# A change to a kernel

A Trainium2 kernel in raw Bass. Each change is traced through the code before it is run; then its result is given, and at the end why.

## The inputs

From the reference program:

~~~python
D_MODEL = 1024
BATCH = 1
SEQ = 256
DEPTH = 2
N_MIXERS = 2
N_META = 16
D_FF = 2816
CONV_WIDTH = 3
HEAD_DIM = 64
V_DIM = 2 * HEAD_DIM
N_HEADS = D_MODEL // (2 * HEAD_DIM)
ROT_DIM = HEAD_DIM // 4
ROPE_THETA = 500000.0
Q_BLOCK = 128
FRONT_PAD = Q_BLOCK - N_META
N_CONV_LAYERS = (DEPTH + N_MIXERS - 1) // N_MIXERS
N_ATTN_LAYERS = DEPTH // N_MIXERS
NORM_EPS = 1e-6
SUBLN_EPS = 1e-5
NEG_INF = -1e30
HGRN_HEADS = 4
HGRN_KEY = 128
HGRN_VAL = 128
HGRN_KW = HGRN_HEADS * HGRN_KEY
HGRN_VW = HGRN_HEADS * HGRN_VAL
HGRN_CHUNK = 64
POOL_WINDOWS = (2, 4, 8, 16)
POOL_GROUP = 128
POOL_WIDTH = POOL_GROUP * len(POOL_WINDOWS)
FOX_HEADS = 16
FOX_HEAD_DIM = 64
FOX_WIDTH = FOX_HEADS * FOX_HEAD_DIM
FOX_BLOCK = 128
EVEN_IN = 2 * HGRN_KW + 2 * HGRN_VW + 2 * POOL_WIDTH
EVEN_MIX = HGRN_VW + POOL_WIDTH
ODD_IN = 4 * FOX_WIDTH + FOX_HEADS
N_EVEN = (DEPTH + 1) // 2
N_ODD = DEPTH // 2
EPS = 1e-6
_drawn_inputs = setup_inputs
def setup_inputs(seed=0):
    out = dict(first_inputs(seed))
    for name, value in second_inputs(seed + 1).items():
        if name != "x":
            out[name + "_2"] = value
    return out
def setup_inputs(seed=0):
    import zlib
    import numpy as np
    out = dict(_drawn_inputs(seed))
    spreads = {}
    factors = {'attn_subln_g': 4.893,
     'ln_ffn2': 3.231,
     'norm_g_2': 5.641,
     'ada_b_2': 5.787,
     'hgrn_lb_2': 8.0,
     'hgrn_onorm_g_2': 8.0,
     'pool_scale_2': 8.0,
     'fox_b_f_2': 4.202,
     'fox_qnorm_g_2': 8.0,
     'fox_knorm_g_2': 8.0}
    for name, (base, spread) in spreads.items():
        noise = np.random.default_rng([zlib.crc32(name.encode()), seed]).standard_normal(out[name].shape)
        drawn = base * np.exp(spread * noise) if base else spread * noise
        out[name] = __import__('jax').numpy.asarray(drawn.astype(out[name].dtype))
    for name, factor in factors.items():
        out[name] = (out[name] * factor).astype(out[name].dtype)
    return out
~~~

## The kernel

This version passes the check below. Parts that the changes do not touch are left out, as marked.

~~~python
import numpy as np
import concourse.bass as bass
from concourse import mybir
from contextlib import ExitStack
F32 = mybir.dt.float32
F32R = mybir.dt.float32r
I32 = mybir.dt.int32
BF16 = mybir.dt.bfloat16
ALU = mybir.AluOpType
ACT = mybir.ActivationFunctionType
AX = mybir.AxisListType
P = 128
D = 1024
DC = D // P
META = 16
SEQ = 256
T = META + SEQ
# ... lines 18 to 22 left out
HEADS = 8
LEVELS = 7
LAMBDA_INIT = 0.8 - 0.6 * float(np.exp(-0.3))
# ... lines 26 to 32 left out
for _name, _n in STAGES:
    FIRST_QUAD[_name] = _q
# ... lines 35 to 37 left out
    return stage.startswith("dn")
def unit_base(stage):
    at = 0
    for name, n in STAGES:
        if name == stage:
            return at
        if wide(name) == wide(stage):
            at += SLOTS * n
    return at
REAL = ("aout", "resa", "pre3", "gu3", "dn3", "res3", "pree", "ein", "preo", "oin")
def toks(phase):
    return slice(META, T) if phase in REAL else slice(0, T)
def width(phase):
    return SEQ if phase in REAL else T
def stage_after(stage):
    names = [n for n, _ in STAGES]
    i = names.index(stage) + 1
    return names[i] if i < len(names) else None
PARAMS, _n = {}, 0
for _name, _count in [("ln_ffn1", 32), ("ln_mix", 32), ("ln_ffn2", 32), ("conv_w", 24), ("subln_g", 1),
                      ("lam", 4), ("c", 8), ("norm_g", 16), ("ada_b", 48), ("hgrn_lb", 12), ("onorm_g", 4),
                      ("pool_scale", 4), ("qnorm_g", 1), ("knorm_g", 1), ("b_f", 1)]:
    PARAMS[_name] = (_n, _count)
# ... lines 61 to 67 stand in the diff
class Steps:
    def __init__(self, sem):
        self.sem, self.total, self.phases, self.now = sem, 0, {}, {}
    def phase(self, name, steps, times=1):
        self.phases[name] = (self.total, steps, times)
        self.total += len(steps) * times
    def at(self, phase, step, i=0):
        base, steps, _ = self.phases[phase]
        return base + len(steps) * i + steps.index(step) + 1
    def step(self, phase, step):
        _, steps, _ = self.phases[phase]
        k = self.now.get(phase, 0)
        assert steps[k % len(steps)] == step, (phase, step, steps[k % len(steps)])
        self.now[phase] = k + 1
        return self.sem
def build(nc, w8, w11, ada_w, params_in, consts_in, masks_in, pool_w, bands_in, fl_w, x_in, out):
    ctx = ExitStack()
    with ctx:
        def sb(name, shape, dt=F32):
            return ctx.enter_context(nc.sbuf_tensor(name, shape, dt))
        def sem(name):
            return ctx.enter_context(nc.semaphore(name))
        raw = sb("raw", [P, SLOTS, W11])
# ... lines 91 to 98 left out
        arena = sb("arena", [P, 32 * T])
        f = arena[:, 24 * T:32 * T].rearrange("p (c t) -> p c t", c=DC)
# ... lines 101 to 106 left out
        sq8 = arena[:, 0:8 * T].rearrange("p (c t) -> p c t", c=DC)
        ada_sum = arena[:, 8 * T:8 * T + 12 * P].rearrange("p (i n) -> p i n", i=12)
        u_t = arena[:, 20 * T:22 * T].rearrange("p (a t) -> p a t", a=2)
        r_x = f[:, 0, :]
        def part(at, n=T):
            return arena[:, at * T:at * T + n]
        q_raw, k_raw, v_t = ([part(first + i) for i in range(2)] for first in (8, 10, 12))
        q_rot, k_rot = ([part(first + i) for i in range(2)] for first in (14, 16))
        q_x, k_x, cos_r, sin_r = (part(at) for at in (18, 19, 20, 21))
        probs = part(0, 2 * (T + P + META)).rearrange("p (c k) -> p c k", c=2)
        at1, at2, atm, head_out = part(4, SEQ), arena[:, 4 * T + SEQ:4 * T + SEQ + P], part(6, SEQ), part(7, SEQ)
        ident_b, causal_b = (arena[:, 22 * T + i * 64:22 * T + i * 64 + 64].bitcast(BF16) for i in range(2))
        KA = P + META
# ... lines 120 to 137 left out
        mod = sb("mod", [P, 2, 3, DC])
# ... lines 139 to 144 left out
        vn = sb("vn", [P, 3, P])
        small = sb("small", [P, 32])
        flat_work = work[:, :, :].rearrange("p a b -> p (a b)")
        band0 = flat_work[:, 0:4 * (P + META)].rearrange("p (g t) -> p g t", g=4)
        band1 = flat_work[:, 4 * (P + META):4 * T].rearrange("p (g t) -> p g t", g=4)
        hg = [arena[:, i * SEQ:(i + 1) * SEQ] for i in range(32)]
        HG_BANK = (0, 1, 2, 3, 6, 7, 0, 1, 2, 3, 6, 7, 2, 3, 6, 7)
        HG_PLACE = (4, 5, 6, 7, 0, 1, 2, 3, 12, 13, 14, 15, 20, 21, 22, 23)
        HG_CHUNKS = (4, 5, 6, 7, 0, 1, 2, 3)
        PAIRS, GATES = 8, 8
        k_all = arena[:, 0:16 * SEQ].rearrange("p (j e t) -> p j e t", j=PAIRS, e=2)
        gates = arena[:, 16 * SEQ:24 * SEQ]
        fox_in = [arena[:, (24 + i) * SEQ:(25 + i) * SEQ] for i in range(6)]
        probs2 = arena[:, 30 * SEQ:33 * SEQ].rearrange("p (e k) -> p e k", e=2)
        ident_c, causal_c = (arena[:, 33 * SEQ + i * 64:33 * SEQ + i * 64 + 64].bitcast(BF16) for i in range(2))
        probs_t = ada_raw[:, :, :].rearrange("p a b -> p (a b)")[:, 0:6 * P].rearrange("p (e k) -> p e k", e=2)
        def fox_bank(u):
            return bank[{2: 7, 3: 3}.get(u, u % 2)]
        def fox_unit(u):
            if u < GATES:
                return gates[:, u * SEQ:(u + 1) * SEQ]
            j, kind = divmod(u - GATES, 3)
            return fox_in[2 * kind + j % 2]
        pool_a = ada_raw[:, :, :].rearrange("p a b -> p (a b)").rearrange("p (g t) -> p g t", g=4)
        pool_b = work[:, :, 0:SEQ]
        bank = [ctx.enter_context(nc.psum_tensor(f"bank{i}", [P, 512], F32)) for i in range(8)]
        STAT, ADA = bank[4], bank[5]
# ... lines 172 to 178 stand in the diff
        def par(name, i=0, n=1):
            a = PARAMS[name][0] + i
            return prm[:, a:a + n]
        def con(name):
            a, n = CONSTS[name]
            return cst[:, a:a + n]
        ident = con("ident")
        CH = [str(c) for c in range(DC)]
        def lagged(first, second, n=DC):
            out_ = []
            for c in range(n + 1):
                if c < n:
                    out_.append((first, c))
                if c:
                    out_.append((second, c - 1))
            return out_
        def names(pairs):
            return [a + str(c) for a, c in pairs]
        pool.phase("setup", ["ones", "eps6", "eps5", "one", "q_half", "one0", "one1"])
        vec.phase("setup", ["lam", "half0", "half1", "half2", "half3", "subg", "gq", "lbm", "lb0", "lb1", "lb2",
                            "lbs", "lbt", "lbr", "lbq", "lbn", "lamd", "laml"])
        act.phase("setup", ["cond", "lame", "lbe"])
# ... lines 201 to 241 left out
        def gu_step(steps, g, step, i):
            if isinstance(i, int) and i == 0:
                first = g + "q" if steps is vec or step == "am" else g + "r"
                return steps.at(first, step)
# ... lines 246 to 248 left out
        vec.phase("mod0", ["mod"])
# ... lines 250 to 259 left out
        vec.phase("mod1", ["mod"])
        declare_ffn(2)
        declare_enter("prea")
        vec.phase("mod2", ["mod"])
        act.phase("first", ["q", "k"])
        pool.phase("prea", ["tr0", "tr1", "tr2"])
        UNITS = SLOTS * QUADS["ain"]
        PERIODS = range(HEADS + 3)
        def head(h):
            return 0 <= h < HEADS
        vec.phase("att", ["ib", "cb", "cr", "sr"])
        for p in PERIODS:
            if head(p - 3):
                vec.phase(f"lo{p - 3}", ["lo"])
            if head(p - 2):
                vec.phase(f"soft{p - 2}", ["r", "l", "bA", "aA", "bB", "aB"])
            if head(p - 1):
                vec.phase(f"rope{p - 1}", ["qc", "kc", "qx", "kx", "qs", "ks"])
            if head(p):
                vec.phase(f"v{p}", ["v"])
            if head(p - 1):
                vec.phase(f"max{p - 1}", ["mA0", "mB0", "mA1", "mB1", "n"])
            if head(p - 2):
                vec.phase(f"full{p - 2}", ["full"])
        for p in PERIODS:
            if head(p) and p:
                act.phase(f"q{p}", ["q"])
            if p == 1:
                act.phase("preas", ["ln", "r"])
            if head(p - 3):
                act.phase(f"hi{p - 3}", ["hi"])
            if head(p) and p:
                act.phase(f"k{p}", ["k"])
            if head(p - 2):
                act.phase(f"at{p - 2}", ["atm", "at1", "at2"])
                act.phase(f"osq{p - 2}", ["osq"])
            if head(p - 1):
                act.phase(f"vn{p - 1}", ["vn", "vm"])
            if head(p - 2):
# ... lines 299 to 309 stand in the diff
            if head(p - 1):
                pe.phase(f"s{p - 1}", ["s0", "s1", "vt"])
            if head(p - 2):
                pe.phase(f"oss{p - 2}", ["oss"])
        declare_out1("aout", "resa")
        declare_enter("pre3")
        declare_ffn(3)
        vec.phase("mod3", ["mod"])
        vec.phase("res3", ["t0", "h0", "t1", "h1", "t2", "h2", "t4", "h4", "t6", "h6"])
        def declare_pre(n):
            act.phase(n, names([("sq", c) for c in range(DC)]) + ["ln", "r"] + names([("hi", c) for c in range(DC)]))
            pe.phase(n, names([("ss", c) for c in range(DC)]))
            vec.phase(n, ["gs"] + names(lagged("t", "lo")))
        declare_pre("pree")
        act.phase("hg", [f"e{v}" for v in range(16)]
                  + ["s2", "eu0", "eu1", "po0", "ei0", "po1", "sq0", "hi4", "hi5", "ei1", "hi6", "hi7"])
        act.phase("hn0", ["ln", "r"])
        act.phase("hg2", ["sq1", "hi0", "hi1"])
        act.phase("hn1", ["ln", "r"])
        act.phase("hg3", ["hi2", "hi3"])
        HG_VEC = [f"{a}{h}" for h in range(4) for a in ("fg", "key", "fm")] + [f"q{h}" for h in range(4)] + ["dg0", "dg1"]
        for i in range(LEVELS):
            HG_VEC += ([f"cp{i - 1}"] if i else []) + [f"qp{i}", f"kp{i}"] + ([f"tp{i}"] if i < LEVELS - 1 else [])
# ... lines 333 to 355 left out
        for p in FOX_PERIODS:
# ... lines 357 to 373 left out
            if pair(p - 1):
                act.phase(f"fv{p - 1}", ["vn"])
# ... lines 376 to 403 left out
        GAIN = {"pre0": ("ln_ffn1", 0), "res0": ("half", 0), "prec": ("ln_mix", 0), "resc": ("ln_mix", 8),
                "pre1": ("ln_ffn2", 0), "res1": ("half", 1), "pre2": ("ln_ffn1", 16), "res2": ("half", 2),
                "prea": ("ln_mix", 16), "resa": ("ln_mix", 24), "pre3": ("ln_ffn2", 16), "res3": ("half", 3)}
        def gain(phase, c):
            name, first = GAIN[phase]
            return half_g[:, first, c:c + 1] if name == "half" else par(name, first + c)
# ... lines 410 to 424 left out
        def _(sp):
# ... lines 426 to 467 left out
            sp.dma_start(out[:, 0:4, :], h[:, 0:4, META:T]).then_inc(out_done, 16)
            for s in range(SLOTS):
                sp.wait_ge(vec.sem, vec.at("oout", f"h{s}", 1))
                sp.dma_start(out[:, 4 + s, :], h[:, 4 + s, META:T]).then_inc(out_done, 16)
            sp.wait_ge(out_done, 16 * 5)
        @block.scalar
        def _(sc):
# ... lines 475 to 509 left out
            def enter(phase, stage):
# ... lines 511 to 519 left out
                for s in range(SLOTS):
                    if stage == "ain" and s == 3:
                        sc.wait_ge(unit_done, SLOTS * FIRST_QUAD["ain"] + 2)
                        sc.activation(q_raw[0], bank[4][:, 0:T], ACT.Copy).then_inc(act.step("first", "q"), 1)
                        sc.activation(k_raw[0], bank[6][:, 0:T], ACT.Copy).then_inc(act.step("first", "k"), 1)
# ... lines 525 to 528 left out
            def pre(phase, ready):
# ... lines 530 to 535 left out
                for c in range(DC):
                    sc.wait_ge(vec.sem, vec.at(phase, f"t{c}"))
                    sc.activation(x_hi[:, c, 0:n], xt[:, c % 2, 0:n], ACT.Identity, bias=mod[:, l, 0, c:c + 1]
# ... lines 539 to 544 left out
            def ffn(k):
# ... lines 546 to 574 left out
                first = GAIN[f"res{k}"][1]
                def dn_quad(i):
                    q = FIRST_QUAD[d] + i
                    for p in range(2):
# ... lines 579 to 584 left out
                        sc.activation(f[:, bass.ds(o, 1), 0:n].rearrange("p a t -> p (a t)"), bank[2 * p][:, 0:n],
                                      ACT.Copy, scale=half_g[:, first, bass.ds(o, 1)]).then_inc(act.step(d, f"f{p}"), 1)
# ... lines 587 to 590 left out
            def evacuate(stage, n, t0=0):
                def quad(i):
                    q = FIRST_QUAD[stage] + i
                    for s in range(SLOTS):
                        sc.wait_ge(unit_done, SLOTS * q + s + 1)
                        sc.activation(arena[:, bass.ds((SLOTS * i + s) * n, n)], bank[s][:, t0:t0 + n], ACT.Copy
# ... lines 597 to 642 left out
            def conv_upper(c):
                sc.wait_ge(vec.sem, vec.at("cin0" if c == 0 else f"cin{3 * c + 2}", f"full{c}"))
                sc.activation(a_hi[:, c, :], arena[:, (3 * c + 1) * T:(3 * c + 2) * T], ACT.Copy).then_inc(act.step("conv", f"hi{c}"), 1)
# ... lines 646 to 661 left out
            def raw_q(h):
                att_done(3 * h)
                sc.activation(q_raw[h % 2], (bank[3] if h == 1 else bank[3 * h % 2])[:, 0:T], ACT.Copy
                              ).then_inc(act.step(f"q{h}", "q"), 1)
            def raw_k(h):
                att_done(3 * h + 1)
                sc.activation(k_raw[h % 2], bank[(3 * h + 1) % 2][:, 0:T], ACT.Copy).then_inc(act.step(f"k{h}", "k"), 1)
            def attn_t(h):
                sc.wait_ge(pe.sem, pe.at(f"tr{h}", "tr"))
                sc.activation(atm[0:META, :], bank[7][0:META, 0:SEQ], ACT.Copy).then_inc(act.step(f"at{h}", "atm"), 1)
# ... lines 672 to 676 left out
            def values(h):
                sc.wait_ge(pe.sem, pe.at(f"s{h}", "vt"))
                sc.activation(vn[:, 0:2, :].rearrange("p a v -> p (a v)"), bank[5][:, 0:2 * P], ACT.Copy
                              ).then_inc(act.step(f"vn{h}", "vn"), 1)
                sc.activation(vn[0:META, 2, :], bank[5][0:META, 2 * P:3 * P], ACT.Copy).then_inc(act.step(f"vn{h}", "vm"), 1)
# ... lines 682 to 693 left out
            def upper_out(h):
                sc.wait_ge(vec.sem, vec.at(f"full{h}", "full"))
                sc.activation(a_hi[:, h, META:T], head_out, ACT.Copy).then_inc(act.step(f"hi{h}", "hi"), 1)
            for p in PERIODS:
                u = 3 * p
                if head(p) and p:
# ... lines 700 to 703 left out
                if head(p - 3):
                    upper_out(p - 3)
                if head(p) and p:
                    raw_k(p)
                    att_split(u + 1)
                if head(p - 2):
                    attn_t(p - 2)
                if head(p):
                    att_split(u + 2)
                if head(p - 2):
                    out_square(p - 2)
                if head(p - 1):
                    values(p - 1)
                if head(p - 2):
                    out_norm(p - 2)
                if head(p - 1):
# ... lines 720 to 748 left out
            def hg_tokens(name, j, at, src, v):
                hg_done(v)
                sc.activation(arena[:, (at + 2 * j) * SEQ:(at + 2 * j + 2) * SEQ], src[:, :], ACT.Copy
# ... lines 752 to 814 left out
            def fox_values(j):
# ... lines 816 to 818 left out
                sc.activation(vn[:, 0:2, :].rearrange("p a v -> p (a v)"), bank[2][:, 0:2 * P], ACT.Copy
                              ).then_inc(act.step(f"fv{j}", "vn"), 1)
# ... lines 821 to 870 left out
        def _(ve):
# ... lines 872 to 892 left out
            def pre(phase):
                ts, n = toks(phase), width(phase)
                l = {"pree": 0, "preo": 1}[phase]
                ve.scalar_tensor_tensor(gs[:, l, :], mod[:, l, 1, :], 1.0, par("norm_g", 8 * l, 8), ALU.add, ALU.mult
# ... lines 897 to 899 left out
                for what, c in lagged("t", "lo"):
# ... lines 901 to 905 left out
                    else:
                        ve.wait_ge(act.sem, act.at(phase, f"hi{c}"))
                        ve.scalar_tensor_tensor(x_lo[:, c, 0:n], xt[:, c % 2, 0:n], mod[:, l, 0, c:c + 1],
# ... lines 909 to 936 left out
            def add_mod(k):
                ve.wait_ge(pe.sem, pe.at(f"dn{k}", "ada"))
                flat = mod[:, :, :, :].rearrange("p l a c -> p (l a c)")
                ve.tensor_tensor(flat[:, 12 * k:12 * k + 12], ADA[:, 0:12], par("ada_b", 12 * k, 12), ALU.add
                                 ).then_inc(vec.step(f"mod{k}", "mod"), 1)
# ... lines 942 to 1006 left out
            def add_halves(stage):
                def quad(i):
                    q = FIRST_QUAD[stage] + i
                    for s in range(SLOTS):
                        part = arena[:, bass.ds((SLOTS * i + s) * SEQ, SEQ)]
# ... lines 1012 to 1022 left out
            for k, (name, first) in enumerate([("ln_ffn1", 8), ("ln_ffn2", 8), ("ln_ffn1", 24), ("ln_ffn2", 24)]):
                ve.tensor_scalar(half_g[:, k, :], par(name, first, 8), 0.5, None, ALU.mult
# ... lines 1025 to 1056 left out
            def scaled(phase, step, u, src):
                ve.tensor_tensor(arena[:, u * T:(u + 1) * T], src[:, 0:T], r_x[:, :], ALU.mult).then_inc(vec.step(phase, step), 1)
            def conv_chunk(phase, c):
                c_, x_, b_ = (arena[:, (3 * c + i) * T:(3 * c + i + 1) * T] for i in range(3))
# ... lines 1061 to 1070 left out
            def conv_lower(phase, c):
                ve.wait_ge(act.sem, act.at("conv", f"hi{c}"))
                ve.tensor_tensor(a_lo[:, c, :], arena[:, (3 * c + 1) * T:(3 * c + 2) * T], a_hi[:, c, :].bitcast(F32),
# ... lines 1074 to 1088 left out
                split_next("cin", u // SLOTS, u % SLOTS)
                if u % 3 == 2:
                    conv_lower(f"cin{u}", u // 3)
            evac_out1("cout")
            enter("resc", "pre1", "gu1")
            ffn(1)
            enter("res1", "pre2", "gu2")
            add_mod(1)
            ffn(2)
            enter("res2", "prea", "ain")
            add_mod(2)
            for s in range(SLOTS):
                split_lo("ain", 1, s)
            ve.wait_ge(tables_in, 80)
            ve.tensor_copy(ident_b[:, :], ident).then_inc(vec.step("att", "ib"), 1)
            ve.tensor_copy(causal_b[:, :], con("causal")).then_inc(vec.step("att", "cb"), 1)
            ve.wait_ge(act.sem, act.at("preas", "r"))
            ve.tensor_tensor(cos_r, con("cos"), r_x[:, :], ALU.mult).then_inc(vec.step("att", "cr"), 1)
            ve.tensor_tensor(sin_r, con("sin"), r_x[:, :], ALU.mult).then_inc(vec.step("att", "sr"), 1)
            own("att", "sr")
            def att_split(u):
                if u >= SLOTS:
# ... lines 1111 to 1123 stand in the diff
                ve.tensor_tensor(k_rot[b], k_rot[b], k_x, ALU.add).then_inc(vec.step(f"rope{h}", "ks"), 1)
            def value(h):
                ve.wait_ge(unit_done, SLOTS * FIRST_QUAD["ain"] + 3 * h + 3)
                ve.tensor_tensor(v_t[h % 2], (bank[(3 * h + 2) % 2] if h else bank[7])[:, 0:T], r_x[:, :], ALU.mult
                                 ).then_inc(vec.step(f"v{h}", "v"), 1)
            def maxima(h):
                for c in range(2):
                    ve.wait_ge(pe.sem, pe.at(f"s{h}", f"s{c}"))
                    for b, (at, n) in enumerate(((0, KA), (KA, T))):
                        i = 2 * c + b
                        ve.reduce_max(small[:, i:i + 1], bank[(4, 6)[c]][:, at:at + n], AX.X
                                      ).then_inc(vec.step(f"max{h}", "AB"[b].join(["m", str(c)])), 1)
                own(f"max{h}", "mB1")
                ve.tensor_scalar(small[:, 8:12], small[:, 0:4], -0.125, None, ALU.mult).then_inc(vec.step(f"max{h}", "n"), 1)
            def softmax(h):
                r = small[:, 24:28]
                ve.wait_ge(act.sem, act.at(f"e{h}", "eB1"))
                ve.reciprocal(r, small[:, 16:20]).then_inc(vec.step(f"soft{h}", "r"), 1)
                own(f"soft{h}", "r")
                ve.tensor_scalar(r[:, 2:4], r[:, 2:4], neg_lam[:, :], None, ALU.mult).then_inc(vec.step(f"soft{h}", "l"), 1)
                own(f"soft{h}", "l")
                for b, (at, n) in enumerate(((0, KA), (KA, T))):
# ... lines 1146 to 1156 left out
            def lower_out(h):
                ve.wait_ge(act.sem, act.at(f"hi{h}", "hi"))
                ve.tensor_tensor(a_lo[:, h, META:T], head_out, a_hi[:, h, META:T].bitcast(F32), ALU.subtract
                                 ).then_inc(vec.step(f"lo{h}", "lo"), 1)
            for p in PERIODS:
                u = 3 * p
                if head(p):
                    att_split(u)
                if head(p - 3):
                    lower_out(p - 3)
                if head(p - 2):
                    softmax(p - 2)
                if head(p - 1):
                    rope(p - 1)
                if head(p):
# ... lines 1172 to 1174 left out
                if head(p - 1):
                    maxima(p - 1)
                if head(p - 2):
# ... lines 1178 to 1185 left out
            for c in (0, 1, 2, 4, 6):
                normed("res3", c, SEQ)
                added("res3", c, slice(META, T), SEQ)
            split_lo("ein", 0, 3)
            pre("pree")
            ar2 = arena[:, 0:32 * SEQ]
            key, qp = ar2[:, 24 * SEQ:28 * SEQ], ar2[:, 28 * SEQ:32 * SEQ]
            st = arena[:, 0:4 * SEQ]
            def hg_split(v):
                split_next("ein", v // SLOTS - 1, v % SLOTS)
            def hg_forget(h_):
                f_, key_ = hg[4 + h_], hg[24 + h_]
                ve.wait_ge(act.sem, act.at("hg", f"e{h_}"))
                ve.tensor_scalar(f_, f_, lb[:, 1, h_:h_ + 1], lb[:, 0, h_:h_ + 1], ALU.mult, ALU.add
                                 ).then_inc(vec.step("hg", f"fg{h_}"), 1)
                own("hg", f"fg{h_}")
                ve.tensor_scalar(key_, f_, -1.0, 1.0, ALU.mult, ALU.add).then_inc(vec.step("hg", f"key{h_}"), 1)
                own("hg", f"key{h_}")
                ve.tensor_scalar(f_, f_, 1.0, None, ALU.min).then_inc(vec.step("hg", f"fm{h_}"), 1)
            def hg_query(h_):
                ve.wait_ge(act.sem, act.at("hg", f"e{4 + h_}"))
                own("hg", f"fm{h_}")
                ve.tensor_tensor(hg[28 + h_], hg[h_], hg[4 + h_], ALU.mult).then_inc(vec.step("hg", f"q{h_}"), 1)
# ... lines 1209 to 1222 left out
            idb = ident.unsqueeze(1).broadcast_to([P, 4, P])
# ... lines 1224 to 1255 left out
            tot = arena[:, 4 * SEQ:8 * SEQ]
# ... lines 1257 to 1299 left out
            def out2(stage, l):
                for i in range(2):
                    q = FIRST_QUAD[stage] + i
                    for s in range(SLOTS):
# ... lines 1304 to 1306 left out
                        ve.scalar_tensor_tensor(h[:, c, META:T], out1_bank(stage, i, s)[:, 0:SEQ], mod[:, l, 2, c:c + 1],
                                                h[:, c, META:T], ALU.mult, ALU.add).then_inc(vec.step(stage, f"h{s}"), 1)
# ... lines 1309 to 1312 left out
            ve.tensor_copy(ident_c, ident).then_inc(vec.step("fl0", "ib"), 1)
            ve.tensor_copy(causal_c, con("causal")).then_inc(vec.step("fl0", "cb"), 1)
# ... lines 1315 to 1402 left out
        def _(gp):
            gp.memset(ones[:, :], 1.0).then_inc(pool.step("setup", "ones"), 1)
            gp.memset(eps6[:, :], 1e-6).then_inc(pool.step("setup", "eps6"), 1)
            gp.memset(eps5[:, :], 1e-5).then_inc(pool.step("setup", "eps5"), 1)
            gp.memset(one[:, :], 1.0).then_inc(pool.step("setup", "one"), 1)
            gp.memset(q_half[:, :, :], 0.0).then_inc(pool.step("setup", "q_half"), 1)
            gp.wait_ge(pool.sem, pool.at("setup", "q_half"))
            gp.memset(q_half[64:65, 0, :], 1.0).then_inc(pool.step("setup", "one0"), 1)
            gp.wait_ge(pool.sem, pool.at("setup", "one0"))
            gp.memset(q_half[0:1, 1, :], 1.0).then_inc(pool.step("setup", "one1"), 1)
            gp.wait_ge(pool.sem, pool.at("setup", "one1"))
            def zero(phase, prev):
                if prev:
                    gp.wait_ge(pe.sem, pe.at(*prev))
                gp.memset(sq_sum[:, :], 0.0).then_inc(pool.step(phase, "zero"), 1)
                gp.wait_ge(pool.sem, pool.at(phase, "zero"))
            def ffn_sums(k, prev):
# ... lines 1420 to 1422 left out
                def add(i, p, phase, j):
                    gp.wait_ge(act.sem, act.at(d, f"sq{p}", i))
                    gp.tensor_tensor(sq_sum[:, 0:n], sq_sum[:, 0:n], sq[:, p, 0:n], ALU.add
                                     ).then_inc(pool.step(phase, f"add{p}"), 1)
                    gp.wait_ge(pool.sem, pool.at(phase, f"add{p}", j))
                with gp.Fori(0, 3) as i:
                    for p in range(2):
                        add(i, p, d + "s", i)
                add(3, 0, d + "t", 0)
            def out1(stage, prev):
                n = width(stage)
                zero(stage, prev)
                for o in range(7):
                    gp.wait_ge(act.sem, act.at(stage, f"sq{o % 4}", o // 4))
                    gp.tensor_tensor(sq_sum[:, 0:n], sq_sum[:, 0:n], sq[:, o % 2, 0:n], ALU.add).then_inc(pool.step(stage, f"add{o}"), 1)
                    gp.wait_ge(pool.sem, pool.at(stage, f"add{o}"))
            def tree(phase):
                n = width(phase)
                gp.wait_ge(act.sem, act.at(phase, "sq7"))
                for i, m in enumerate((4, 2, 1)):
                    if i:
                        gp.wait_ge(pool.sem, pool.at(phase, f"tr{i - 1}"))
                    gp.tensor_tensor(sq8[:, 0:m, 0:n], sq8[:, 0:m, 0:n], sq8[:, m:2 * m, 0:n], ALU.add
                                     ).then_inc(pool.step(phase, f"tr{i}"), 1)
            tree("pre0")
            ffn_sums(0, None)
            tree("prec")
            out1("cout", ("res0", "ss"))
            tree("pre1")
            ffn_sums(1, ("resc", "ss"))
# ... lines 1453 to 1458 stand in the diff
            gp.wait_ge(pe.sem, pe.at("preo", "ss7"))
            gp.memset(k_all[64:128, :, 0, :], 0.0).then_inc(pool.step("cum", "z0"), 1)
            gp.wait_ge(pool.sem, pool.at("cum", "z0"))
            gp.memset(k_all[0:64, :, 1, :], 0.0).then_inc(pool.step("cum", "z1"), 1)
            gp.wait_ge(pool.sem, pool.at("cum", "z1"))
            gp.wait_ge(vec.sem, vec.at("cum", "ncum"))
            gp.dma_start(k_all[64:65, :, 0, :], pool_b[0:8, 3, :]).then_inc(cum_in, 16)
            gp.dma_start(k_all[0:1, :, 1, :], pool_b[8:16, 3, :]).then_inc(cum_in, 16)
        @block.tensor
        def _(te):
            def product(dst, s, w, rhs_hi, rhs_lo, first, last):
                a = w * P
                te.matmul(dst, w_hi[:, s, a:a + P], rhs_hi, start=first, stop=False)
                te.matmul(dst, w_hi[:, s, a:a + P], rhs_lo, start=False, stop=False)
                return te.matmul(dst, w_lo[:, s, a:a + P], rhs_hi, start=False, stop=last)
            def product_halves(dst, s, w, both, first, last):
                a = w * P
                te.matmul(dst.rearrange("p (a t) -> p a t", a=2), w_hi[:, s, a:a + P], both, start=first, stop=False)
                return te.matmul(dst[:, 0:SEQ], w_lo[:, s, a:a + P], both[:, 0, :], start=False, stop=last)
            def project_halves(stage, free, k_ready):
                def quad(i):
                    q = FIRST_QUAD[stage] + i
# ... lines 1481 to 1628 left out
                last.then_inc(unit_done, 1)
            ffn(0)
            first_quad("prec", "cin", T)
            def cin_free(u):
                return (vec.sem, vec.at("cin0" if u < 4 else f"cin{u}", f"e{u}"))
            second_quad("prec", "cin", T, cin_free(3))
            for u in range(8, SLOTS * QUADS["cin"]):
                te.wait_ge(w_lo_ready, SLOTS * FIRST_QUAD["cin"] + u + 1)
                te.wait_ge(*cin_free(u - 4))
                unit("cin", bank[u % SLOTS], u % SLOTS, T)
            out1("cout", "resc", k_ready=lambda k: (vec.sem, vec.at("cin0" if k == 0 else f"cin{3 * k + 2}", f"lo{k}")))
            first_quad("pre1", "gu1", T)
            ffn(1)
            first_quad("pre2", "gu2", T)
            ffn(2)
            first_quad("prea", "ain", T)
            def ain_unit(u):
                te.wait_ge(w_lo_ready, SLOTS * FIRST_QUAD["ain"] + u + 1)
                if u >= 6:
                    h, kind = (u - 2) // 3, (u - 2) % 3
                    if kind == 2:
                        te.wait_ge(vec.sem, vec.at(f"v{h}", "v"))
# ... lines 1651 to 1666 stand in the diff
                for c in range(2):
                    rows = slice(64 * c, 64 * c + 64)
                    dst = bank[(4, 6)[c]]
                    te.matmul(dst[:, 0:KA], q_rot[b][rows, 0:P], k_rot[b][rows, 0:KA], start=True, stop=False)
                    te.matmul(dst[:, META:KA], ident_b[:, :], causal_b[:, :], start=False, stop=True)
                    te.matmul(dst[:, KA:KA + T], q_rot[b][rows, P:SEQ], k_rot[b][rows, 0:T], start=True, stop=False)
# ... lines 1673 to 1678 stand in the diff
            def attn_t(h):
                te.wait_ge(vec.sem, vec.at(f"soft{h}", "aB"))
                if h:
                    te.wait_ge(vec.sem, vec.at(f"full{h - 1}", "full"))
                a, b = probs[:, 0, 0:KA], probs[:, 0, KA:KA + T]
                te.transpose(bank[7][0:META, 0:P], a[:, 0:META], ident)
                te.transpose(bank[7][0:META, P:SEQ], b[:, 0:META], ident)
                te.transpose(bank[7][:, SEQ:SEQ + P], a[:, META:KA], ident)
                te.transpose(bank[7][:, SEQ + P:2 * SEQ], b[:, META:KA], ident)
                te.transpose(bank[3][:, 0:P], b[:, KA:T], ident).then_inc(pe.step(f"tr{h}", "tr"), 1)
            def head_sum(h):
                te.wait_ge(act.sem, act.at(f"at{h}", "at2"))
                te.wait_ge(act.sem, act.at(f"vn{h}", "vm"))
                dst = bank[3][:, P:P + SEQ]
                te.matmul(dst, vn[0:META, 2, :], atm[0:META, :], start=True, stop=False)
                te.matmul(dst, vn[:, 0, :], at1, start=False, stop=False)
                te.matmul(dst[:, P:SEQ], vn[:, 1, :], at2, start=False, stop=True).then_inc(pe.step(f"o{h}", "o"), 1)
            def square_sum(h):
                te.wait_ge(act.sem, act.at(f"osq{h}", "osq"))
                te.matmul(bank[7][:, 0:SEQ], ones[:, :], sq[:, 0, 0:SEQ], start=True, stop=True).then_inc(pe.step(f"oss{h}", "oss"), 1)
            def aout_part(units, heads):
                for s in units:
                    te.wait_ge(w_lo_ready, SLOTS * FIRST_QUAD["aout"] + s + 1)
                for k in heads:
                    te.wait_ge(vec.sem, vec.at(f"lo{k}", "lo"))
                    for s in units:
                        last = product(out1_bank("aout", 0, s)[:, 0:SEQ], s, k, a_hi[:, k, META:T], a_lo[:, k, META:T],
                                       k == 0, k == DC - 1)
# ... lines 1707 to 1713 stand in the diff
            ain_unit(5)
# ... lines 1715 to 1721 stand in the diff
                head_sum(p - 2)
# ... lines 1723 to 1733 stand in the diff
            square_sum(last - 1)
            te.wait_ge(act.sem, act.at(f"vn{last}", "vm"))
            aout_part((3,), range(0, 6))
            aout_part((0, 1, 2), range(5, 6))
            aout_part((0, 1, 2, 3), range(6, 7))
            attn_t(last)
            head_sum(last)
            square_sum(last)
            aout_part((0, 1, 2, 3), range(7, 8))
            def aout_last():
                for s in range(SLOTS):
                    te.wait_ge(w_lo_ready, SLOTS * FIRST_QUAD["aout"] + SLOTS + s + 1)
                    if s == 3:
                        te.wait_ge(act.sem, act.at("aout", "f0", 0))
                    for k in range(DC):
                        if s == 3 and k == 5:
                            res_most("resa", pool.at("aout", "add6"))
                        last = product(out1_bank("aout", 1, s)[:, 0:SEQ], s, k, a_hi[:, k, META:T], a_lo[:, k, META:T],
                                       k == 0, k == DC - 1)
                    last.then_inc(unit_done, 1)
                res_last("resa", act.at("aout", "sq3", 1))
            aout_last()
# ... lines 1756 to 1764 left out
            def hg_tokens(dst, v, blk):
# ... lines 1766 to 1769 left out
                for k in range(DC):
                    ks = slice(k * P, (k + 1) * P)
                    te.matmul(out_, x_hi[:, k, ts], w_hi[:, s:s + 2, ks], start=k == 0, stop=False)
                    te.matmul(out_, x_lo[:, k, ts], w_hi[:, s:s + 2, ks], start=False, stop=False)
                    last = te.matmul(out_, x_hi[:, k, ts], w_lo[:, s:s + 2, ks], start=False, stop=k == DC - 1)
                if blk:
                    last.then_inc(unit_done, 2)
            ar = arena[:, 0:32 * SEQ]
# ... lines 1778 to 1789 left out
            def hg_pooled(j):
                te.wait_ge(act.sem, act.at("hg", f"eu{j}"))
                for e in range(2):
# ... lines 1793 to 1795 left out
                    te.matmul(dst[:, 0:P + META], u0, band0[:, g, :], start=True, stop=False)
                    te.matmul(dst[:, P:P + META], u1, band1[:, g, 0:META], start=False, stop=True)
                    last = te.matmul(dst[:, P + META:SEQ], u1, band1[:, g, META:P], start=True, stop=True)
# ... lines 1799 to 1892 left out
            def fox_sums(j):
                te.wait_ge(act.sem, act.at(f"fk{j}", "sq"))
                if j:
                    te.wait_ge(act.sem, act.at(f"fv{j - 1}", "vn"))
                for e in range(2):
                    last = te.matmul(bank[5][:, e * SEQ:(e + 1) * SEQ], con("ones64"), sq[:, e, 0:SEQ], start=True, stop=True)
# ... lines 1899 to 1901 left out
                te.transpose(bank[2][:, 0:P], v_[:, 0:P], ident)
                te.transpose(bank[2][:, P:2 * P], v_[:, P:2 * P], ident).then_inc(pe.step(f"fn{j}", "vt"), 1)
            def fox_scores(j):
                te.wait_ge(vec.sem, vec.at(f"fqk{j}", "k1"))
                if j == 0:
                    te.wait_ge(cum_in, 32)
# ... lines 1908 to 1913 left out
            def fox_probs_t(j):
                if j:
                    te.wait_ge(vec.sem, vec.at(f"ff{j - 1}", "full"))
                for e in range(2):
                    te.wait_ge(vec.sem, vec.at(f"fs{j}", f"p{e}B"))
                    for i in range(3):
                        last = te.transpose(bank[(7, 3)[e]][:, i * P:(i + 1) * P], probs2[:, e, i * P:(i + 1) * P], ident)
                    last.then_inc(pe.step(f"ft{j}", f"t{e}"), 1)
            def fox_heads(j):
                te.wait_ge(act.sem, act.at(f"ft{j}", "t1"))
                te.wait_ge(act.sem, act.at(f"fv{j}", "vn"))
                for e in range(2):
                    ps = slice(64 * e, 64 * e + 64)
                    te.matmul(bank[7][ps, 0:SEQ], vn[:, 0, ps], probs_t[:, e, 0:SEQ], start=True, stop=False)
                    last = te.matmul(bank[7][ps, P:SEQ], vn[:, 1, ps], probs_t[:, e, SEQ:3 * P], start=False, stop=True)
# ... lines 1929 to 1968 left out
            te.wait_ge(act.sem, act.at(f"fv{final}", "vn"))
# ... lines 1970 to 1986 left out
def interleave(*groups):
    return np.stack(groups, axis=1).reshape(-1, *groups[0].shape[1:])
def gate_up(w):
    u = unit_tiles(w)
    return interleave(u[:FC], u[FC:])
def down(w):
    u = w.reshape(2, HALF, P, DC, P).transpose(3, 0, 2, 1, 4)
    return u.reshape(2 * DC, P, W11)
def by_chunk(u):
    return interleave(u[8:16], u[16:24], u[0:8])
EVEN_ODD = np.concatenate([np.arange(0, 16, 2), np.arange(1, 16, 2)])
def gates_first(u):
    return np.concatenate([u[24:32], interleave(u[0:8], u[8:16], u[16:24])])
def gates_middle(u):
    return np.concatenate([u[4:8], u[0:4], u[12:16], u[20:24], u[16:20], u[8:12]])
def by_head(u):
    return interleave(u[0:8], u[8:16], u[16:24])
def columns(v):
    return v.reshape(-1, P).T
def padded(v):
    out = np.zeros((P, v.shape[1]), v.dtype)
    out[:v.shape[0]] = v
    return out
def constants():
    c = np.zeros((P, N_CONSTS), np.float32)
    def put(name, value):
# ... lines 2013 to 2029 stand in the diff
    put("ones64", (np.arange(P)[:, None] // 64 == np.arange(P)[None, :] // 64).astype(np.float32))
    m = np.zeros((P, LEVELS, 64), np.int32)
    for i in range(LEVELS):
        b = 1 << i
        t = np.array([2 * b * n + b + r for n in range(64 // b) for r in range(b)])
        s = np.arange(P)
        m[:, i] = (s[:, None] // (2 * b) == t[None, :] // (2 * b)) & (s[:, None] % (2 * b) < b)
    return c, m
def bands():
    whole = np.zeros((4, SEQ, SEQ), np.float64)
    for g in range(4):
        w = 2 << g
        for t in range(SEQ):
            first = max(0, t - w + 1)
            whole[g, first:t + 1, t] = 1.0 / (t + 1 - first)
            whole[g, t, t] -= 1.0
    b0 = whole[:, 0:P, 0:P + META].transpose(1, 0, 2).reshape(P, -1)
    b1 = whole[:, P:SEQ, P:SEQ].transpose(1, 0, 2).reshape(P, -1)
    return np.concatenate([b0, b1], axis=1).astype(np.float32).reshape(P, 4, T)
def layout(i):
    w8 = [gate_up(i["ffn1_w_gu"][0])]
    w8 += [by_chunk(unit_tiles(i["conv_w_in"][0])), unit_tiles(i["conv_w_out"][0]), gate_up(i["ffn2_w_gu"][0]), gate_up(i["ffn1_w_gu"][1]),
# ... lines 2052 to 2055 left out
    ada = np.concatenate([unit_tiles(i["ada_w_2"][l]) for l in range(2)]).reshape(48, P, DC, P)
    p = {
# ... lines 2058 to 2063 left out
        "qnorm_g": np.tile(i["fox_qnorm_g_2"][0], 2)[:, None], "knorm_g": np.tile(i["fox_knorm_g_2"][0], 2)[:, None],
# ... lines 2065 to 2067 left out
    x = np.concatenate([i["meta_tokens"], i["x"][0]]).T.reshape(DC, P, T).transpose(1, 0, 2)
    return {
        "w8": np.concatenate(w8), "w11": np.concatenate(w11), "ada_w": ada,
        "params": np.concatenate([p[n] for n in PARAMS], axis=1), "consts": c, "level_masks": m,
# ... lines 2072 to 2076 left out
def kernel(**inputs):
# ... lines 2078 to 2080 left out
    arrays = {n: np.ascontiguousarray(a) for n, a in layout({n: np.asarray(a) for n, a in inputs.items()}).items()}
# ... lines 2082 to 2086 left out
    return np.ascontiguousarray(got.transpose(1, 0, 2).reshape(1, D, SEQ).transpose(0, 2, 1))
~~~

## The check

Each version is built for the chip and then run in the instruction-level simulator with its race detector on. The run must end, and the outputs must be finite and agree with the reference within bounds. A version can fail by a data race, a semaphore race, a deadlock, NaN or inf, wrong values, a read of memory that it has not written, or a refusal by the build. The simulator fills memory that was never written with NaN and refuses most reads of bytes that still belong to an earlier tile.

## Change 1, to the kernel above

~~~diff
--- before.py
+++ after.py
@@ -61,7 +61,7 @@
     _n += _count
 N_PARAMS = _n
 CONSTS, _n = {}, 0
-for _name, _count in [("ident", P), ("ropeswap", P), ("causal", P), ("ones64", P), ("cos", T), ("sin", T)]:
+for _name, _count in [("ident", P), ("causal", P), ("ones64", P), ("cos", T), ("sin", T)]:
     CONSTS[_name] = (_n, _count)
     _n += _count
 N_CONSTS = _n
@@ -172,7 +172,7 @@
         raw_in = [sem(f"raw_in{s}") for s in range(SLOTS)]
         w_hi_ready, w_lo_ready, unit_done = sem("w_hi_ready"), sem("w_lo_ready"), sem("unit_done")
         ada_in, out_done = sem("ada_in"), sem("out_done")
-        cum_in = sem("cum_in")
+        cum_in, swap_in = sem("cum_in"), sem("swap_in")
         params_in_, x_in_, tables_in = sem("params_in"), sem("x_in"), sem("tables_in")
         act_b, vec_b, pe_b = (Steps(sem(n)) for n in ("scalar_softmax_steps", "vector_softmax_steps", "tensor_softmax_steps"))
         act, vec, pe, pool = (Steps(sem(n)) for n in ("scalar_steps", "vector_steps", "tensor_steps", "gpsimd_steps"))
@@ -299,11 +299,9 @@
                 act.phase(f"on{p - 2}", ["ln", "r"])
             if head(p - 1):
                 act.phase(f"e{p - 1}", ["eA0", "eB0", "eA1", "eB1"])
-        pe.phase("swap0", ["pq", "pk"])
+        pool.phase("swap", ["z"])
         pe.phase("prea", ["ss"])
         for p in PERIODS:
-            if head(p - 1) and p > 1:
-                pe.phase(f"swap{p - 1}", ["pq", "pk"])
             if head(p - 2):
                 pe.phase(f"tr{p - 2}", ["tr"])
                 pe.phase(f"o{p - 2}", ["o"])
@@ -1111,13 +1109,13 @@
                     split_next("ain", u // SLOTS, u % SLOTS)
             def rope(h):
                 b = h % 2
-                qr, qx = q_raw[b][:, META:T], q_x[:, 0:SEQ]
+                qr, qx = q_raw[b][:, META:T], q_x[:, META:T]
                 ve.wait_ge(act.sem, act.at(*((f"k{h}", "k") if h else ("first", "k"))))
                 ve.tensor_tensor(q_rot[b][:, 0:SEQ], qr, cos_r[:, META:T], ALU.mult).then_inc(vec.step(f"rope{h}", "qc"), 1)
                 ve.tensor_tensor(k_rot[b], k_raw[b], cos_r, ALU.mult).then_inc(vec.step(f"rope{h}", "kc"), 1)
-                ve.wait_ge(pe.sem, pe.at(f"swap{h}", "pk"))
-                ve.tensor_tensor(qx, bank[5][:, 0:SEQ], sin_r[:, META:T], ALU.mult).then_inc(vec.step(f"rope{h}", "qx"), 1)
-                ve.tensor_tensor(k_x, bank[2][:, 0:T], sin_r, ALU.mult).then_inc(vec.step(f"rope{h}", "kx"), 1)
+                ve.wait_ge(swap_in, 64 * h + 64)
+                ve.tensor_tensor(qx, qx, sin_r[:, META:T], ALU.mult).then_inc(vec.step(f"rope{h}", "qx"), 1)
+                ve.tensor_tensor(k_x, k_x, sin_r, ALU.mult).then_inc(vec.step(f"rope{h}", "kx"), 1)
                 own(f"rope{h}", "qx")
                 ve.tensor_tensor(q_rot[b][:, 0:SEQ], q_rot[b][:, 0:SEQ], qx, ALU.add).then_inc(vec.step(f"rope{h}", "qs"), 1)
                 own(f"rope{h}", "kx")
@@ -1453,6 +1451,17 @@
             tree("pre2")
             ffn_sums(2, ("res1", "ss"))
             tree("prea")
+            raw_qk = arena[:, 8 * T:12 * T].rearrange("p (x b t) -> p x b t", x=2, b=2)
+            swapped = arena[:, 18 * T:20 * T].rearrange("p (x t) -> p x t", x=2)
+            gp.memset(swapped, 0.0).then_inc(pool.step("swap", "z"), 1)
+            gp.wait_ge(pool.sem, pool.at("swap", "z"))
+            for h_ in range(HEADS):
+                gp.wait_ge(act.sem, act.at(*((f"k{h_}", "k") if h_ else ("first", "k"))))
+                if h_:
+                    gp.wait_ge(vec.sem, vec.at(f"rope{h_ - 1}", "ks"))
+                for a in (0, 8, 64, 72):
+                    b = a ^ 8
+                    gp.dma_start(swapped[a:a + 8, :, :], raw_qk[b:b + 8, :, h_ % 2, :]).then_inc(swap_in, 16)
             out1("aout", ("res2", "ss"))
             tree("pre3")
             ffn_sums(3, ("resa", "ss"))
@@ -1651,16 +1660,6 @@
                     else:
                         te.wait_ge(act.sem, act.at(*((f"q{h}", "q"), (f"k{h}", "k"))[kind]))
                 unit("ain", bank[u % 2], u % SLOTS, T)
-            def swapped(h):
-                te.wait_ge(act.sem, act.at(*((f"k{h}", "k") if h else ("first", "k"))))
-                if h:
-                    te.wait_ge(act.sem, act.at(f"vn{h - 1}", "vm"))
-                else:
-                    te.wait_ge(vec.sem, vec.at("mod2", "mod"))
-                te.matmul(bank[5][:, 0:SEQ], con("ropeswap"), q_raw[h % 2][:, META:T], start=True, stop=True
-                          ).then_inc(pe.step(f"swap{h}", "pq"), 1)
-                te.matmul(bank[2][:, 0:T], con("ropeswap"), k_raw[h % 2], start=True, stop=True
-                          ).then_inc(pe.step(f"swap{h}", "pk"), 1)
             def scores(h):
                 b = h % 2
                 te.wait_ge(vec.sem, vec.at(f"rope{h}", "ks"))
@@ -1673,6 +1672,10 @@
                     te.matmul(dst[:, 2 * KA:KA + T], ident_b[:, :], causal_b[:, :], start=False, stop=True
                               ).then_inc(pe.step(f"s{h}", f"s{c}"), 1)
                 te.wait_ge(vec.sem, vec.at(f"v{h}", "v"))
+                if h:
+                    te.wait_ge(act.sem, act.at(f"vn{h - 1}", "vm"))
+                else:
+                    te.wait_ge(vec.sem, vec.at("mod2", "mod"))
                 te.transpose(bank[5][:, 0:P], v_t[b][:, META:KA], ident)
                 te.transpose(bank[5][:, P:2 * P], v_t[b][:, KA:T], ident)
                 te.transpose(bank[5][0:META, 2 * P:3 * P], v_t[b][:, 0:META], ident).then_inc(pe.step(f"s{h}", "vt"), 1)
@@ -1707,7 +1710,6 @@
                         if k == DC - 1:
                             last.then_inc(unit_done, 1)
             te.wait_ge(tables_in, 80)
-            swapped(0)
             ain_unit(4)
             te.wait_ge(pool.sem, pool.at("prea", "tr2"))
             te.matmul(bank[4][:, 0:T], ones[:, :], sq8[:, 0, :], start=True, stop=True).then_inc(pe.step("prea", "ss"), 1)
@@ -1715,7 +1717,6 @@
             scores(0)
             for p in range(2, HEADS):
                 ain_unit(3 * p)
-                swapped(p - 1)
                 ain_unit(3 * p + 1)
                 attn_t(p - 2)
                 ain_unit(3 * p + 2)
@@ -1723,11 +1724,9 @@
                 scores(p - 1)
                 square_sum(p - 2)
             last = HEADS - 1
-            swapped(last)
             te.wait_ge(vec.sem, vec.at(f"v{last}", "v"))
             aout_part((0, 1), range(0, 5))
             attn_t(last - 1)
-            te.wait_ge(vec.sem, vec.at(f"rope{last}", "kx"))
             aout_part((2,), range(0, 5))
             head_sum(last - 1)
             scores(last)
@@ -2013,17 +2012,14 @@
         a, n = CONSTS[name]
         c[:value.shape[0], a:a + n] = value
     put("ident", np.eye(P, dtype=np.float32))
-    swap = np.zeros((P, P), np.float32)
     cos, sin = np.ones((P, T), np.float32), np.zeros((P, T), np.float32)
     inv = np.float32(500000.0) ** (-np.arange(0, 16, 2, dtype=np.float32) / np.float32(16))
     ang = np.arange(T, dtype=np.float32)[None, :] * inv[:, None].astype(np.float32)
     for s in range(2):
         for i in range(8):
             a, b = 64 * s + i, 64 * s + 8 + i
-            swap[b, a], swap[a, b] = -1.0, 1.0
             cos[a], cos[b] = np.cos(ang[i]), np.cos(ang[i])
-            sin[a], sin[b] = np.sin(ang[i]), np.sin(ang[i])
-    put("ropeswap", swap)
+            sin[a], sin[b] = -np.sin(ang[i]), np.sin(ang[i])
     put("cos", cos)
     put("sin", sin)
     put("causal", np.where(np.arange(P)[None, :] <= np.arange(P)[:, None], 0.0, NEG).astype(np.float32))
~~~

### Trace

1. The hunks, in order.
- CONSTS loses `ropeswap`; later columns of `cst` move down by 128.
- A new semaphore, `swap_in`.
- Phases: `pe` loses `swap{h}`; `pool` gains `swap` with one step, `z`.
- `rope`: `qx` moves to `q_x[:, META:T]`. It waits on `swap_in` and multiplies arena parts 18 and 19 in place, where it used to read banks 5 and 2.
- Pool: a memset of `swapped` (18T:20T), then 8 heads of 4 SBUF-to-SBUF DMAs from 8T:12T.
- PE: `swapped` is removed with its waits on `k{h}`, `vn{h-1}` and `mod2`. The last two move into `scores`, before the transposes into bank 5.
- Call sites: `swapped(0)`, `swapped(p - 1)` and `swapped(last)` go, as does the wait on `rope{last}` `kx`.
- `constants`: the swap matrix goes, and rows `a` of `sin` are negated.

2. Arithmetic of the swap. The old matmul gave out[a] = -in[b] and out[b] = in[a], both times sin. The new DMA for a=0 has b=8, so rows 0-7 take rows 8-15; a=8 takes rows 0-7; a=64 and a=72 do the same at 64-79. Rows `a` then meet -sin and rows `b` meet +sin, so the values are equal. The other rows hold the memset zero, and sin is 0 there, so they stay zero through every in-place multiply.

3. Views. `raw_qk` has x strides of 2T and b strides of T from 8T: x=0 gives parts 8 and 9 (`q_raw`), x=1 gives 10 and 11 (`k_raw`). `swapped` has x=0 at 18 (`q_x`) and x=1 at 19 (`k_x`). Each DMA moves (8, 2, 272) on both sides, with dim 0 alone stepping partitions. These are plain fp32 copies, legal from the GpSimd queue.

4. Semaphore counts. Head 0 adds 4 x 16 = 64 and `rope(0)` waits for 64; head 3 waits for 256; head 7 waits for 512. Can a later DMA fill an earlier count? Head h+1 is issued only after `vec.at(f"rope{h_ - 1}", "ks")`, which follows `rope`'s own wait for the full total. So no two heads are in flight together, and the Trainium skill's warning in the DMA page about two transfers sharing one semaphore is met, since only the complete sum is awaited.

5. Reuse of the buffers. The DMA for head h writes `q_x` and `k_x` after `ks` of h-1, the last reader. Could `raw_q(h+2)` overwrite `q_raw[h%2]` under the DMA? Its source, unit 3(h+2), is issued on PE after `scores(h)`, which waits `rope{h}` `ks`, which follows `swap_in`. For h=0 that is unit 6 after `scores(0)`; for h=5, unit 21 after `scores(5)`. The body of `att_done` is left out, but its data must come from that unit. The chain holds.

6. The memset. It follows `tree("prea")`, which waits for `prea` `sq7`, and ACT has already written sq8 in the same arena by then. Vector sees the zeros through `z`, then the DMA, then `swap_in`. `pool.phase("swap")` is declared between `prea` and `aout`, as in the program, so the step counts agree. Pool reaches `out1("aout")` only after k7 and rope6, but nothing earlier needs that phase, so no cycle appears.

7. Waits lost at the end. `swapped(last)` made PE wait for k7, whose source is bank 22 % 2 = 0. Does `aout_part((0, 1), ...)` now overwrite it early? At p=7 PE runs `head_sum(5)`, which waits `at5` `at2`. ACT issues `attn_t(5)` after `raw_k(7)`, so k7 is done. Bank 1 is covered by q7 (awaited in `ain_unit(23)`) and by the wait on `v{last}`. Bank 2 no longer has a rope reader, so the removed `kx` wait guards nothing there.

8. Waits lost in the middle. `ain_unit(3p)` waits k{p-1} itself and `ain_unit(3p+1)` waits v{p-1}. Bank 5's transposes now wait `vn{h-1}` or `mod2` directly. These hold.

9. Waits lost at the start. `swapped(0)` made PE wait for `("first", "k")`. What else leaned on it? ACT reads `bank[4][:, 0:T]` into `q_raw[0]` as `first` `q`, then bank 6 as `first` `k`. PE now runs `ain_unit(4)`, then `te.wait_ge(pool.sem, pool.at("prea", "tr2"))`, then `te.matmul(bank[4][:, 0:T], ones[:, :], sq8[:, 0, :], start=True, stop=True)`. That writes the bank holding q of head 0.

10. Can anything remaining order it? For u=4, `ain_unit` skips its `u >= 6` branch, leaving only `w_lo_ready` for quad 1, slot 0. In ACT's `enter` loop, the `first` copies sit at `s == 3`, after slots 0 to 2 were handled, so slot 0's split does not imply them. Vector's `split_lo("ain", 1, 0)` needs that slot only. `tr2` rests on `prea` `sq7`, and act's `first` is declared after `declare_enter("prea")`, so `sq7` comes before `first` `q`. `tables_in` is a load of constants. `ain_unit(5)` comes after the bank 4 matmul. No printed wait on PE covers the read.

11. Check of step 10 for a hidden link. The split lines of `enter`, and `unit`, are left out; what they must do for slots 0 to 3 gives no edge from `first` `q` to unit 4. In time the copy likely comes first: ACT reaches it soon after unit 2, while PE still has units 3 and 4 to run. Values may therefore be right. The order is nonetheless not enforced, and the PSUM page says a TensorE write against a ScalarE read in one bank and quadrant is a collision that must be guarded by semaphore.

12. Bank 6 by the same test: `scores(0)` writes banks 4 and 6 after `rope0` `ks`, which waits `first` `k`. That one is ordered.

13. Weighing. The DMA path, signs, counts and buffer reuse hold. The one fault found is the bank 4 write of `prea` `ss`, which lost its order against ACT's read of q0 when `swapped(0)` went. It exists on every schedule as a missing edge, though timing may hide the clash. The forecast is a data race on bank 4, with some chance that an unseen wait closes it.

Verdict before the run: it fails with a data race (chance of passing: 24 in 100).

### Result

The version failed with a data race.

~~~text
PsumBankConflict: PSUM bank conflict (core 0): PE WRITE(bank4) and the earlier Activation READ(bank4) both use PSUM bank 4, partitions 0-31, and nothing orders them: the earlier instruction is Activation instruction #811 and engine PE is only synchronized with Activation instructions through #808.
Prior Instruction I-2204 : ACT Activation wait:S[unit_done]>=214 out=[dt.float32@arena_set+2176:[[8704, 128], [1, 272]]] in=[dt.float32@bank4_set:[[512, 128], [1, 272]], 0, 1, 0] func=ActivationFunctionType.Copy  update:S[scalar_steps]++1
Current Instruction I-10033 :  PE Matmult wait:S[gpsimd_steps]>=54 out=[dt.float32@bank4_set:[[512, 128], [1, 272]]] in=[dt.float32@arena_set:[[8704, 128], [1, 272]], dt.float32@ones_set:[[128, 128], [1, 128]]] start_tensor_calc=True stop_tensor_calc=True tile_size=(128, 128) tile_position=(0, 0)  update:S[tensor_steps]++1
~~~

## Trying a fix

Steps 9 and 10 found this: Activation #811, waiting on `unit_done` >= 214, is `first` `q` reading bank 4; the Matmult waiting on `gpsimd_steps` >= 54 is `prea` `ss`. PE is synchronized with Activation only through #808, so PE needs back the wait lost with `swapped(0)`.

~~~diff
--- before.py
+++ after.py
@@ -1711,4 +1711,5 @@
                             last.then_inc(unit_done, 1)
             te.wait_ge(tables_in, 80)
+            te.wait_ge(act.sem, act.at("first", "k"))
             ain_unit(4)
             te.wait_ge(pool.sem, pool.at("prea", "tr2"))
~~~

The wait for `first` `k` also covers `first` `q`, so bank 4 is free before `prea` `ss` writes it. It stands where `swapped(0)` had the same wait, and those copies need only ain units issued earlier, so no cycle follows. Bank 5 keeps its `mod2` wait in `scores(0)`. What remains is a second fault hidden so far, in the DMA exchange or in an order that another removed wait supplied. Chance of passing: 84 in 100.

The patched version passed the check.

The run confirms that the new wait orders head 0's q copy before the bank 4 write and opens no deadlock; the patched version was not run on a chip. It cures the fault but orders more than needed: unit 4, which writes bank 0, and the `k` copy are held in too. A wait for `first` `q` just before the `prea` `ss` matmul would also order the two; that version was not run. "need only ain units issued earlier" is too narrow: the copies also follow the earlier slots of ACT's `enter` loop, partly left out.

## Why change 1 failed

The rule is in the PSUM page of the Trainium skill: a TensorE write and a ScalarE read of one bank and quadrant must be ordered by semaphore. Before the change the wait for `("first", "k")` inside `swapped(0)` did that, since `k` follows `q` on ACT. A chip raises `PSUM_COLLISION` if the two overlap in time; a write landing before the read would give head 0 a wrong q.

The trace in hindsight. The forecast was right. Steps 9 and 10 decided it and hold. Step 10 leaned on the left-out `enter` lines, and step 11 on those and the left-out body of `unit`; the message settles that doubt, and with it step 13's doubt about an unseen wait, for it finds no order between the read and the write. Step 5 rested on the unseen body of `att_done`; the patched version keeps the DMA path unchanged and passed, which settles that order for the simulator alone.

To carry over. When a block that held a semaphore wait is removed from an engine's stream, list the later instructions, on that engine and on those that wait for it, that relied on the wait. Check that each is still ordered after the earlier conflicting accesses of other engines to the same memory; in PSUM any two accesses by different engines to one bank and quadrant conflict.
